# A change to a kernel

A Trainium2 kernel in raw Bass. Each change is traced through the code before it is run; then its result is given, and at the end why.

## The inputs

From the reference program:

~~~python
D_MODEL = 1024
BATCH = 1
SEQ = 256
DEPTH = 2
BLOCK = 128
EPS = 1e-6
NEG = -1e30
MLA_HEADS = 8
MLA_Q_RANK = 256
MLA_KV_RANK = 128
MLA_NOPE = 64
MLA_ROPE = 32
MLA_V = 64
MLA_WIDTH = MLA_HEADS * MLA_V
ROPE_THETA = 10000.0
SWA_HEADS = 8
SWA_KV_HEADS = 2
SWA_GROUP = SWA_HEADS // SWA_KV_HEADS
SWA_HEAD_DIM = 64
SWA_WINDOW = 128
SWA_WIDTH = SWA_HEADS * SWA_HEAD_DIM
SWA_KV_WIDTH = SWA_KV_HEADS * SWA_HEAD_DIM
DIFF_HEADS = 4
DIFF_HEAD_DIM = 64
DIFF_WIDTH = DIFF_HEADS * 2 * DIFF_HEAD_DIM
REL_BUCKETS = 32
REL_MAX_DIST = 128
REL_HEADS = SWA_HEADS + DIFF_HEADS
N_BRANCH = 3
IN_SPLITS = (MLA_Q_RANK, MLA_KV_RANK, MLA_ROPE, MLA_WIDTH,
             SWA_WIDTH, SWA_KV_WIDTH, SWA_KV_WIDTH, SWA_WIDTH,
             DIFF_WIDTH, DIFF_WIDTH, DIFF_WIDTH, DIFF_WIDTH,
             N_BRANCH * D_MODEL)
IN_COLS = sum(IN_SPLITS)
N_EVEN = (DEPTH + 1) // 2
N_ODD = DEPTH // 2
LRU_WIDTH = D_MODEL // 2
LRU_BLOCKS = 8
LRU_BLOCK = LRU_WIDTH // LRU_BLOCKS
TOP_K = 2
def setup_inputs(seed=0):
    out = dict(first_inputs(seed))
    for name, value in second_inputs(seed + 1).items():
        if name != "x":
            out[name + "_2"] = value
    return out
def setup_inputs(seed=0):
    import zlib
    import numpy as np
    out = dict(_drawn_inputs(seed))
    spreads = {}
    factors = {'g_q': 4.65,
     'sink': 8.0,
     'norm_mix_2': 2.936,
     'norm_ffn_2': 2.77,
     'norm_final_2': 8.11,
     'ev_ga_b_2': 8.0,
     'ev_gx_b_2': 8.0,
     'ev_f_b_2': 15.131,
     'od_gate_b_2': 5.156,
     'od_head_norm_2': 4.667}
    for name, (base, spread) in spreads.items():
        noise = np.random.default_rng([zlib.crc32(name.encode()), seed]).standard_normal(out[name].shape)
        drawn = base * np.exp(spread * noise) if base else spread * noise
        out[name] = __import__('jax').numpy.asarray(drawn.astype(out[name].dtype))
    for name, factor in factors.items():
        out[name] = (out[name] * factor).astype(out[name].dtype)
    return out
~~~

## The kernel

This version passes the check below. Parts that the changes do not touch are left out, as marked.

~~~python
from contextlib import ExitStack
import numpy as np
import concourse.bass as bass
from concourse import mybir
F32 = mybir.dt.float32
F32R = mybir.dt.float32r
I32 = mybir.dt.int32
U32 = mybir.dt.uint32
ALU = mybir.AluOpType
ACT = mybir.ActivationFunctionType
AX_X = mybir.AxisListType.X
P = 128
EPS = 1e-6
NEG = -1e30
HEAD = 64
# ... lines 16 to 18 left out
def shape_constants(S):
# ... lines 20 to 41 left out
    chunkmask = ((i // 64 == j // 64) & (j <= i))
# ... lines 43 to 47 left out
    before = (j < i)
    flip = np.eye(P)[::-1]
    iota = np.tile(np.arange(P)[None, :], (P, 1))
    out = dict(ident=np.eye(P), onehot=onehot, window=window, cos=cos, sin=sin, rot=rot, causal=causal,
               chunkmask=chunkmask, restart=restart, pick=pick, before=before,
# ... lines 53 to 57 left out
    def tick(self, sem, *step, by=1):
        self.counts[sem.name] = self.counts.get(sem.name, 0) + by
        self.counts[(sem.name, *step)] = self.counts[sem.name]
        return by
    def when(self, sem, *step):
        return self.known.get((sem.name, *step), 1)
def two_blocks(nc, A, C, out, known):
    _, S, D = A["x"].shape
    L = A["w_in"].shape[0]
    KD, NT = D // P, S // P
    FF = A["ev_ffn_w1_2"].shape[2]
    NE, _, FE = A["od_exp_w1_2"].shape[1:]
    SLOT, RING = 2176, 6
    ticks = Ticks(known)
    tick, when = ticks.tick, ticks.when
# ... lines 73 to 77 left out
    def split(t, *shape):
        if len(shape) == 2:
            return t.rearrange("p (a b) -> p a b", b=shape[1])
        if len(shape) == 3:
            return t.rearrange("p (a b c) -> p a b c", b=shape[1], c=shape[2])
        return t
# ... lines 84 to 87 left out
    BLK = 512
    EHALF, ERING = KD * BLK // 2, 14
    POOL = EHALF * ERING
    PIECE, PIECES = KD * P, 4
# ... lines 92 to 99 left out
    def place(*shape):
        n = int(np.prod(shape))
        t = pool[:, taken[0]:taken[0] + n]
        taken[0] += n
        assert taken[0] <= POOL, taken[0]
        return split(t, *shape)
    expert_ring = pool
    ident = sb("ident", P)
# ... lines 108 to 113 left out
    sq_flat = sb("sq", KD * S, within=dense)
    probs = split(sq_flat, 4, NT, S)
    sq = split(sq_flat, KD, S)
# ... lines 117 to 134 left out
    before, iota = mean[256], mean[128]
# ... lines 136 to 154 left out
    vc = place(NT, 512)
    window_sb = vc[0:12, 0]
    subsq = qn
    ada_sum, ada_product = place(2, S), place(KD, S)
    rot, cos, sin = place(P), place(S), place(S)
    taken[0] = 0
    mask = place(P)
    clog = place(S)
    conv = place(4, S + 3)
    xc, yr = place(4, S), place(4, S)
    qf, kf = place(2, 4, S), place(2, 4, S)
    vf = place(NT, 512)
    rg, ig, ag, ug = place(4, S), place(4, S), place(4, S), place(4, S)
    mixed = place(4, S)
    lru_w = place(2, 4, P)
    flogw = rg.rearrange("p a b -> p (a b)").rearrange("p (k n) -> p k n", k=KD)
    taken[0] = 0
    gq, gk, glog = place(4, S), place(4, S), place(4, S)
# ... lines 173 to 180 stand in the diff
    decay = place(4, 4)
    ERING_FIRST = 8
    assert taken[0] <= (ERING_FIRST - 2) * EHALF
    taken[0] = (ERING_FIRST - 2) * EHALF
    gz, go = place(8, S), place(8, S)
    assert taken[0] <= ERING_FIRST * EHALF
    taken[0] = 0
    hidden = place(4, S)
    silu = place(4, S)
    bank = [ctx.enter_context(nc.psum_tensor(f"bank{i}", [P, 512], F32))[:, :] for i in range(8)]
    vec_at, rows = {}, []
    def vector_rows(name, ap, n, dst):
        vec_at[name] = (len(rows) and rows[-1][3] or 0)
        rows.append((dst, ap, n, vec_at[name] + n))
# ... lines 195 to 197 left out
    NA = rows[-1][3]
    for name in ("g_q", "g_kv", "g_sub", "ev_conv_b_2", "ev_ga_b_2", "ev_gx_b_2", "ev_lambda_2", "od_gate_b_2",
# ... lines 200 to 203 left out
    def vec(name, i, n=1):
        a = vec_at[name] + i
        return vecs[:, a:a + n]
# ... lines 207 to 230 left out
    loaded_gla, loaded_moe = sem("loaded_gla"), sem("loaded_moe")
# ... lines 232 to 235 left out
    psum_ready = sem("psum_ready")
    act_step, dve_step = sem("act_step"), sem("dve_step")
    x_ready, h_ready, sq_ready, rstd_ready = sem("x_ready"), sem("h_ready"), sem("sq_ready"), sem("rstd_ready")
# ... lines 239 to 244 left out
    proj_ready = sem("proj_ready")
    tanh_ready = sem("tanh_ready")
    z_ready, cn_ready, rope_ready = sem("z_ready"), sem("cn_ready"), sem("rope_ready")
# ... lines 248 to 253 left out
    gla_act, gla_dve, gstate_ready = sem("gla_act"), sem("gla_dve"), sem("gstate_ready")
    gscore_ready, go_ready = sem("gscore_ready"), sem("go_ready")
# ... lines 256 to 265 left out
    def item(key, src, shape=None, copies=None):
# ... lines 267 to 270 left out
        at = (n % RING) * SLOT
# ... lines 272 to 281 left out
    for l in range(L):
# ... lines 283 to 290 left out
        for key, a, b in edges:
            if key == "qb":
                for i in range(2):
                    src = cols("w_in", l, a, b)
# ... lines 295 to 298 left out
            elif key == "ckv":
                src = cols("w_in", l, a, b)
# ... lines 301 to 328 left out
    for n, key in enumerate(EVEN_IN):
# ... lines 330 to 332 left out
    NF = FF // 256
    for i in range(NF + 1):
        if i < NF:
            item(("f1", i), cols("ev_ffn_w1_2", 0, 256 * i, 256 * i + 256))
            item(("f3", i), cols("ev_ffn_w3_2", 0, 256 * i, 256 * i + 256))
        if i > 0:
# ... lines 339 to 345 stand in the diff
        item(("odout", i), cols("od_w_out_2", 0, 256 * i, 256 * i + 256))
    item(("router",), cols("od_router_2", 0, 0, NE))
    pieces = [((key,), j) for key in EVEN_IN for j in range(2)] + [(("evout", i), j) for i in range(4) for j in range(2)]
    for i in range(NF + 1):
        if i < NF:
            pieces += [((w, i), j) for j in range(2) for w in ("f1", "f3")]
# ... lines 352 to 354 left out
    piece_no = {pc: n for n, pc in enumerate(pieces)}
    piece_used = {}
    def piece_source(n):
        key, j = pieces[n]
        tile = stream[where[key]][0]
        return tile[:, j] if key[0] == "f2" else tile[:, :, P * j:P * j + P]
    def piece_tiles(n, *shape):
        return [split(t[:, n % PIECES], *shape) for t in (piece_hi, piece_lo)]
    written, freed_at = {}, {}
    def wrote(*key):
        tick(psum_ready, *key)
        return 1
    def psum(eng, *key):
        eng.wait_ge(psum_ready, when(psum_ready, *key))
        return bank[known.get(("bank", *key), 0)]
# ... lines 370 to 376 left out
    SCALE = {"a": float(HEAD + ROPE) ** -0.5, "b": HEAD ** -0.5, "c": HEAD ** -0.5, "f": HEAD ** -0.5}
# ... lines 378 to 381 left out
    CHUNKS = 4
# ... lines 383 to 407 left out
    def at(sem, i, *step, items=0):
# ... lines 409 to 412 left out
    def _(pe):
# ... lines 414 to 416 left out
        def claim(group, key, freed_by, *step):
            n = order[group][turn[group] % 4]
            turn[group] += 1
            if n in busy:
                pe.wait_ge(busy[n][0], busy[n][1])
            busy[n] = (freed_by, when(freed_by, *step))
            ticks.counts[("bank", *key)] = n
            return bank[n]
        def take(*key):
            n = where[key]
            pe.wait_ge(slot_loaded[n % RING], loaded_at[n])
            return stream[n][0]
        def release(*key):
            freed_at[where[key]] = (psum_ready, ticks.counts["psum_ready"])
        def chunk(key, group, freed_by, step, K, left, right, cols=S, rows=P, base=0, fresh=None):
            b = claim(group, key, freed_by, *step)
            for k in range(K):
                if fresh:
                    pe.wait_ge(h_ready, when(h_ready, *fresh, k))
                m = nc.tensor.matmul(b[base:base + rows, 0:cols], left(k), right(k), start=(k == 0), stop=(k == K - 1))
            m.then_inc(psum_ready, wrote(*key))
            return b
        def mean_square(key, n, scale, tile=sq, first=0):
            b = claim("gemm", ("ms", *key), rstd_ready, *key)
            for k in range(n):
                pe.wait_ge(sq_ready, when(sq_ready, *key, k))
                m = nc.tensor.matmul(b[:, 0:S], mean[scale], tile[:, first + k], start=(k == 0), stop=(k == n - 1))
            m.then_inc(psum_ready, wrote("ms", *key))
        def project(slot, key, n, freed_by, src=h, K=KD, first=0, fresh=None):
            for m in range(n):
                chunk((*key, first + m), "gemm", freed_by, (*key, first + m), K,
                      lambda k: slot[:, k, P * m:P * m + P], lambda k: src[:, k], fresh=fresh if m == 0 else None)
        def project_tokens(slot, key, width, freed_by, src=h, K=KD, a=0):
# ... lines 450 to 465 left out
        def project_piece(item_key, j, key, freed_by, fresh=None):
            w = take_piece(item_key, j, KD, P)
            b = claim("gemm", key, freed_by, *key)
            for k in range(KD):
                if fresh:
                    pe.wait_ge(left_ready, when(left_ready, *fresh, k))
                m = product(b[:, 0:S], [t[:, k] for t in w], (left_hi[:, k], left_lo[:, k]), k == 0, k == KD - 1)
            m.then_inc(psum_ready, wrote(*key))
            release_piece(item_key, j)
        def project_tokens_pieces(item_key, key, freed_by):
            for j in range(2):
                take_piece(item_key, j)
            n = piece_no[item_key, 0] % PIECES
            w = [t[:, n:n + 2].rearrange("p j (k n) -> p j k n", k=KD) for t in (piece_hi, piece_lo)]
            b = claim("gemm", key, freed_by, *key)
            for t in range(NT):
                for k in range(KD):
                    m = product(b[:, t * 256:t * 256 + 256],
                                [a[:, k, t * P:t * P + P] for a in (left_hi, left_lo)], [a[:, :, k] for a in w],
                                k == 0, k == KD - 1)
            m.then_inc(psum_ready, wrote(*key))
            for j in range(2):
                release_piece(item_key, j)
# ... lines 489 to 522 left out
        def scores(u):
# ... lines 524 to 533 left out
            for t in range(NT):
                s = b[:, S * t:S * t + S]
                r = slice(HEAD * (i % 2), HEAD * (i % 2) + HEAD)
                tok = slice(P * t, P * t + P)
# ... lines 538 to 557 left out
        def values(u):
# ... lines 559 to 561 left out
            at = {"a": HEAD * i, "b": HEAD * (i // 4), "c": P * (i // 2)}[br]
# ... lines 563 to 596 left out
        for l in range(L):
# ... lines 598 to 676 left out
            slot = [None]
# ... lines 678 to 706 left out
        chunk(("flog",), "gemm", clog_ready, ("flog",), KD, lambda k: flogw[:, k], lambda k: h[:, k],
              fresh=("mix", 0))
        def project_rows(name):
            for c in range(4):
                project_piece((name + "1" * (c // 2),), c % 2, (name, c), proj_ready,
                              fresh=("mix", 0) if (name, c) == ("xr", 0) else None)
# ... lines 713 to 762 left out
        pe.wait_ge(proj_ready, when(proj_ready, "kf", 3))
        pe.wait_ge(clog_rows, when(clog_rows, "all"))
# ... lines 765 to 782 left out
        def clear_sums():
            for n in range(4):
                if 4 + n in busy:
                    pe.wait_ge(*busy.pop(4 + n))
                nc.tensor.matmul(bank[4 + n], zeros_sb[:, 0:P], zeros_sb, start=True, stop=False,
                                 skip_group_check=True)
# ... lines 789 to 797 left out
        def up(i):
            for j in range(2):
                b = claim("gemm", ("up", i, j), hidden_ready, "ffn", i, j)
                for a, name in enumerate(("f1", "f3")):
# ... lines 802 to 807 left out
                    m.then_inc(psum_ready, wrote("up", i, j, a))
                    release_piece((name, i), j)
        up(0)
        for i in range(NF):
            if i + 1 < NF:
                up(i + 1)
            for j in range(2):
                pe.wait_ge(hidden_ready, when(hidden_ready, "parts", i, j))
                m = down(i, j, i == NF - 1 and j == 1)
                m.then_inc(psum_ready, wrote("down", i, j))
                release_piece(("f2", i), j)
# ... lines 819 to 878 stand in the diff
        b = claim("gemm", ("logits",), route_ready, "logits")
        for t in range(NT):
            for k in range(KD):
                if t == 0:
                    pe.wait_ge(h_ready, when(h_ready, "ffn", 1, k))
                m = nc.tensor.matmul(b[:, 8 * t:8 * t + 8], h[:, k, P * t:P * t + P], w[:, k], start=(k == 0),
                                     stop=(k == KD - 1))
        m.then_inc(psum_ready, wrote("logits"))
        release("router")
        for name, src, ready in (("h", h, None), ("x", x, None)):
            for t in range(NT):
                for g in range(2):
                    b = claim("attn", (name + "tok", t, g), tok_ready, name, t, g)
                    for c in range(4):
                        m = nc.tensor.transpose(b[:, P * c:P * c + P], src[:, 4 * g + c, P * t:P * t + P], ident)
                    m.then_inc(psum_ready, wrote(name + "tok", t, g))
        pe.wait_ge(loaded_moe, when(loaded_moe, "all"))
# ... lines 896 to 903 left out
        m.then_inc(psum_ready, wrote("pos"))
# ... lines 905 to 924 left out
        for g, m in gather():
            m.then_inc(psum_ready, wrote("gather", g))
# ... lines 927 to 929 left out
        m.then_inc(item_products, tick(item_products, by=max(span(item_products), 1)))
        ticks.counts[("item_products", "begin")] = ticks.counts["item_products"]
        count = pe.value_load(item_count[0:1, 0:1].bitcast(I32), min_val=NE, max_val=MAXI)
        with pe.Fori(0, count) as i:
            def weights(q, a):
                pe.wait_ge(item_vector, at(item_vector, i, "lo", q))
# ... lines 936 to 994 left out
    def _(act):
        def fetch(s, dst, src, **how):
            act.dma_start(dst, src, **how).then_inc(s, tick(s, by=16))
        for dst, ap, n, end in rows:
# ... lines 999 to 1015 left out
        for dst, name in ((rot, "rot"), (cos, "cos"), (sin, "sin")):
# ... lines 1017 to 1036 left out
        def squares(key, n, src, ready, behind=lambda k: None):
# ... lines 1038 to 1041 left out
        def piece_upper(n):
            if n >= len(pieces):
                return
            i = where[pieces[n][0]]
            act.wait_ge(slot_loaded[i % RING], loaded_at[i])
            if n >= PIECES:
                act.wait_ge(psum_ready, piece_used[n - PIECES])
            src = piece_source(n)
            nc.scalar.activation(piece_tiles(n, *src.shape[1:])[0], src, ACT.Copy)\
                .then_inc(piece_hi_ready, tick(piece_hi_ready, n))
# ... lines 1052 to 1054 left out
        def root(*key, slot=0):
            b = psum(act, "ms", *key)
            nc.scalar.activation(rstd[:, slot], b[:, 0:S], ACT.Sqrt, bias=eps)\
                .then_inc(root_ready, tick(root_ready, *key))
        def copy_out(key, dst, n=S):
            b = psum(act, *key)
            nc.scalar.activation(dst, b[0:dst.shape[0], 0:n], ACT.Copy).then_inc(proj_ready, tick(proj_ready, *key))
        def half_tanh(key, dst):
            b = psum(act, *key)
            nc.scalar.activation(dst, b[:, 0:S], ACT.Tanh, scale=0.5).then_inc(tanh_ready, tick(tanh_ready, *key))
        def exps(u):
# ... lines 1066 to 1068 left out
            src = bank[known.get(("bank", "s", br, l, i), 0)] if br == "a" else None
            for t in range(NT):
                s = src[:, S * t:S * t + S] if br == "a" else sbias[:, n % 2, t]
                m = nc.scalar.activation(probs[:, n % 4, t], s, ACT.Exp, bias=nmx[:, n % 4, t:t + 1],
                                         scale=SCALE["a"] if br == "a" else 1.0, accum_out=den[:, n % 4, t:t + 1])
# ... lines 1074 to 1195 left out
        def lru_gate(g, c):
            b = psum(act, "lru", g, c)
            nc.scalar.activation((rg, ig)[g][:, c], b[:, 0:S], ACT.Tanh, scale=0.5,
                                 bias=halfb[:, 4 * g + c:4 * g + c + 1]).then_inc(lru_act, tick(lru_act, "gate", g, c))
# ... lines 1200 to 1230 left out
        nc.scalar.activation(ug, ug, ACT.Sqrt, scale=-1.0).then_inc(lru_act, tick(lru_act, "root"))
        def fox_exps(i):
# ... lines 1233 to 1238 left out
            m.then_inc(exp_ready, tick(exp_ready, "exp", "f", i))
# ... lines 1240 to 1248 left out
        def fox_v(j):
            b = psum(act, "vf", j)
            nc.scalar.activation(vf[:, :, 256 * j:256 * j + 256], b.rearrange("p (t n) -> p t n", t=NT), ACT.Copy)\
                .then_inc(proj_ready, tick(proj_ready, "vf", j))
# ... lines 1253 to 1273 left out
        for p in range(UP, piece_no[("gq",), 0]):
# ... lines 1275 to 1282 left out
            piece_upper(p + PIECES)
        squares(("mix", 1), KD, x, lambda k: (x_ready, when(x_ready, "ffn", k)))
        root("mix", 1)
        for k in range(KD):
            left_upper(("mix", 1), k, h[:, k], h_ready, when(h_ready, "mix", 1, k))
        act.wait_ge(psum_ready, when(psum_ready, "ms", "mix", 1))
        fetch(loaded_gla, chunkmask, C["chunkmask"])
        fetch(loaded_gla, restart, C["restart"])
# ... lines 1291 to 1317 stand in the diff
                .then_inc(gla_act, tick(gla_act, "enb", hd))
            nc.scalar.activation(decay[:, hd], glog[:, hd, 63:256:64], ACT.Exp).then_inc(gla_act, tick(gla_act, "decay", hd))
            for n in range(CHUNKS):
# ... lines 1321 to 1341 stand in the diff
        fetch(loaded_moe, before, C["before"])
        fetch(loaded_moe, iota, C["iota"])
        ticks.counts[("loaded_moe", "all")] = ticks.counts["loaded_moe"]
        for name, dst in (("h", h_tok), ("x", acc)):
            for t in range(NT):
                for g in range(2):
                    b = psum(act, name + "tok", t, g)
                    nc.scalar.activation(dst[:, t, 512 * g:512 * g + 512], b, ACT.Copy)\
                        .then_inc(tok_ready, tick(tok_ready, name, t, g))
        act.wait_ge(route_ready, when(route_ready, "diff"))
        nc.scalar.activation(route[:, 8:10, 1:2], route[:, 8:10, 0:1], ACT.Exp).then_inc(route_act, tick(route_act, "exp"))
        act.dma_start(norm_row, A["norm_final_2"].partition_broadcast(P)).then_inc(loaded_norm, tick(loaded_norm, by=16))
        GB = (7, 2)
        for g in range(2):
            psum(act, "gather", g)
            m = nc.scalar.activation(xe_hi[:, 4 * g:4 * g + 4].rearrange("p a b -> p (a b)"), bank[GB[g]], ACT.Copy)
            if g == 0:
                m.then_inc(route_act, tick(route_act, "xe0"))
        m.then_inc(item_scalar, tick(item_scalar, by=max(span(item_scalar), 1)))
# ... lines 1361 to 1368 left out
        with act.Fori(0, count) as i:
            for q, (w, blk, half) in enumerate(halves):
                act.wait_ge(expert_loaded[q % ERING], i * (16 * NH // ERING) + 16 * (q // ERING + 1))
                act.wait_ge(item_products, at(item_products, i, "half", q - 3) if q >= 3 else
# ... lines 1373 to 1377 left out
                for step, n in after(q):
                    if step == "hid":
                        act.wait_ge(item_products, at(item_products, i, "half", nth[3, n, 1]))
                        nc.scalar.activation(hid, bank[2 * (n % 2)], ACT.Silu)\
                            .then_inc(item_scalar, tick(item_scalar, "silu", n))
                    elif step == "hT":
                        act.wait_ge(item_products, at(item_products, i, "turned", n))
                        nc.scalar.activation(hT_hi.rearrange("p a b -> p (a b)"), bank[6], ACT.Copy)\
                            .then_inc(item_scalar, tick(item_scalar, "hT", n))
                    elif step == "gateT":
                        act.wait_ge(item_products, at(item_products, i, "gateT"))
                        nc.scalar.activation(gateT, bank[7][:, 0:S], ACT.Copy)\
                            .then_inc(item_scalar, tick(item_scalar, "gateT"))
                    elif step == "xe":
                        for g in range(2):
                            act.wait_ge(item_products, at(item_products, i, "gather", g))
                            nc.scalar.activation(xe_hi[:, 4 * g:4 * g + 4].rearrange("p a b -> p (a b)"), bank[GB[g]],
                                                 ACT.Copy).then_inc(item_scalar, tick(item_scalar, "xe", g))
# ... lines 1396 to 1402 left out
        nc.scalar.activation(ssum, ssum, ACT.Sqrt, scale=1.0 / D, bias=eps).then_inc(last_scalar, tick(last_scalar, "root"))
    @block.vector
    def _(dve):
        V = nc.vector
        def link(m):
            m.then_inc(dve_step, tick(dve_step))
            dve.wait_ge(dve_step, ticks.counts["dve_step"])
# ... lines 1410 to 1422 left out
        V.tensor_copy(vecs[:, 0:NA + NB], b[:, 0:NA + NB]).then_inc(vecs_ready, tick(vecs_ready, "all"))
# ... lines 1424 to 1475 left out
        def gate(name, dst, *key):
            dve.wait_ge(tanh_ready, when(tanh_ready, name, *key))
            V.scalar_tensor_tensor(dst, dst, 1.0, bank_of(name, *key)[:, 0:S], ALU.add, ALU.mult)\
                .then_inc(z_ready, tick(z_ready, name, *key))
        def stats(u):
# ... lines 1481 to 1483 left out
            src = b.rearrange("p (t k) -> p t k", t=NT)
            if br != "a":
                for t in range(NT):
                    bias = table[:, i if br == "b" else 8 + i // 2, P * (1 - t):P * (1 - t) + S]
# ... lines 1488 to 1490 left out
                src = sbias[:, n % 2]
# ... lines 1492 to 1548 left out
        for l in range(L):
# ... lines 1550 to 1601 left out
            for n, br in enumerate("abc"):
                for c in range(KD):
                    b = psum(dve, "wo" + br, l, c)
                    dst = h[:, c] if br == "a" else tmp[:, c % 2]
# ... lines 1606 to 1619 left out
        def piece_lower(n):
            if n >= len(pieces):
                return
            dve.wait_ge(piece_hi_ready, when(piece_hi_ready, n))
            src = piece_source(n)
            hi, lo = piece_tiles(n, *src.shape[1:])
            V.tensor_tensor(lo, src, hi.bitcast(F32), ALU.subtract).then_inc(piece_ready, tick(piece_ready, n))
            freed_at[where[pieces[n][0]]] = (piece_ready, ticks.counts["piece_ready"])
# ... lines 1628 to 1631 left out
        def normed(key, weights, parts=False):
# ... lines 1633 to 1653 left out
        V.scalar_tensor_tensor(tmp[:, 0], clog, -1.0, clog, ALU.mult, ALU.max).then_inc(clog_ready, tick(clog_ready, "abs"))
# ... lines 1655 to 1667 left out
        V.tensor_scalar(tmp[:, 0], tmp[:, 0], 1.0, None, ALU.add).then_inc(clog_ready, tick(clog_ready, "one"))
# ... lines 1669 to 1704 left out
        def fox_normalise(i):
            n = i % 4
            p = probs[:, n].rearrange("p a b -> p (a b)")
            dve.wait_ge(exp_ready, when(exp_ready, "exp", "f", i))
# ... lines 1709 to 1738 left out
        for p in range(UP, piece_no[("gq",), 0]):
# ... lines 1740 to 1752 left out
            piece_lower(p + PIECES)
        def add_sums(name, *key):
            dve.wait_ge(psum_ready, when(psum_ready, *key))
            for c in range(KD):
                V.tensor_tensor(x[:, c], bank[4 + c // 2][:, S * (c % 2):S * (c % 2) + S], x[:, c], ALU.add)\
                    .then_inc(x_ready, tick(x_ready, name, c))
# ... lines 1759 to 1770 stand in the diff
        dve.wait_ge(loaded_gla, when(loaded_gla, "all"))
# ... lines 1772 to 1814 stand in the diff
        V.tensor_copy(route[:, 0:2, 0:8], b[:, 0:16].rearrange("p (t e) -> p t e", e=8))\
            .then_inc(route_ready, tick(route_ready, "logits"))
        dve.wait_ge(route_ready, when(route_ready, "logits"))
        for t in range(NT):
            link(V.max(route[:, 2 + t, 0:8], route[:, t, 0:8]))
# ... lines 1820 to 1823 left out
        dve.wait_ge(route_act, when(route_act, "exp"))
# ... lines 1825 to 1846 left out
        dve.wait_ge(loaded_moe, when(loaded_moe, "all"))
# ... lines 1848 to 1853 left out
        V.tensor_scalar(second, b[:, 16:24], float(P), None, ALU.is_gt)\
            .then_inc(pos_ready, tick(pos_ready, "all"))
        dve.wait_ge(pos_ready, when(pos_ready, "all"))
# ... lines 1857 to 1879 left out
        m.then_inc(item_vector, tick(item_vector, by=max(span(item_vector), 1)))
# ... lines 1881 to 1886 left out
            V.tensor_tensor(a, bank[(2, 3, 6, 7)[r]], a, ALU.add).then_inc(sem, tick(sem, "add", r))
# ... lines 1888 to 1933 left out
    def _(pool_engine):
# ... lines 1935 to 1957 left out
        pool_engine.wait_ge(psum_ready, when(psum_ready, "ms", "sub", L - 1, 3))
        n = where[("flog",)]
        pool_engine.wait_ge(slot_loaded[n % RING], loaded_at[n])
        G.tensor_copy(flogw.rearrange("p k (a b) -> p k a b", b=8),
                      stream[n][0].unsqueeze(2).broadcast_to([P, KD, P // 8, 8]))\
            .then_inc(flog_spread, tick(flog_spread, "all"))
        freed_at[n] = (flog_spread, ticks.counts["flog_spread"])
        pool_engine.wait_ge(psum_ready, when(psum_ready, "ms", "mix", 0))
        G.memset(lru_w, 0.0).then_inc(lru_pool, tick(lru_pool, "cleared"))
        pool_engine.wait_ge(proj_ready, when(proj_ready, "yr", 3))
# ... lines 1968 to 1977 left out
        pool_engine.wait_ge(clog_sum, when(clog_sum, "all"))
        for e in range(2):
            own = 64 - 64 * e
            for dst, r, scale in ((qf, own, 1.0 / SCALE["f"]), (kf, own + 32, -1.0 / SCALE["f"])):
                G.tensor_scalar(dst[r:r + 32, e], clog[r:r + 32].unsqueeze(1).broadcast_to([32, 4, S]), scale, None,
                                ALU.mult).then_inc(clog_rows, tick(clog_rows, "all"))
                pool_engine.wait_ge(clog_rows, ticks.counts["clog_rows"])
    @block.sync
    def _(sp):
        sp.dma_start(xin, A["x"][0].rearrange("(t p) d -> p t d", p=P)).then_inc(x_in, tick(x_in, "x", by=16))
        sp.dma_start(ident, C["ident"]).then_inc(x_in, tick(x_in, "ident", by=16))
        w13 = {w: A[f"od_exp_w{w}_2"].rearrange("l e (a k p) f -> (l e) a p k f", a=2, p=P) for w in (1, 3)}
        w2 = A["od_exp_w2_2"].rearrange("l e (a k p) n -> (l e) a p k n", k=2, p=P)
        def load(e, q):
            w, blk, half = halves[q]
            dst = ring_slot(q)
            if w == 2:
                src, dst = w2[e, 2 * blk + half], split(dst, 2, D)
            else:
                src, dst = w13[w][e, half][:, :, BLK * blk:BLK * blk + BLK], split(dst, 4, BLK)
            sp.dma_start(dst, src).then_inc(expert_loaded[q % ERING], 16)
        sp.wait_ge(loaded_rows, when(loaded_rows, "all"))
        for n, (_, copies) in enumerate(stream):
            if n >= RING:
# ... lines 2002 to 2008 stand in the diff
        for q in range(ERING - 2, ERING):
            load(0, q)
        sp.wait_ge(route_ready, when(route_ready, "items"))
        count = sp.value_load(item_count[0:1, 0:1].bitcast(I32), min_val=NE, max_val=MAXI)
        def expert(i):
            return sp.value_load(item_expert[0:1, bass.ds(i, 1)].bitcast(I32), min_val=0, max_val=NE - 1)
        with sp.Fori(0, count - 1) as i:
            e, following = expert(i), expert(i + 1)
            for q in range(NH):
                sp.wait_ge(item_vector, at(item_vector, i, "lo", q))
# ... lines 2019 to 2023 left out
        for q in range(NH - ERING):
            sp.wait_ge(item_vector, at(item_vector, count, "lo", q, items=-1))
            load(e, q + ERING)
        for t in range(NT):
            sp.wait_ge(last_vector, when(last_vector, "out", t))
            sp.dma_start(out[0, P * t:P * t + P, :], acc[:, t]).then_inc(stored, tick(stored, by=16))
        sp.wait_ge(stored, ticks.counts["stored"])
# ... lines 2031 to 2054 left out
~~~

## The check

Each version is built for the chip and then run in the instruction-level simulator with its race detector on. The run must end, and the outputs must be finite and agree with the reference within bounds. A version can fail by a data race, a semaphore race, a deadlock, NaN or inf, wrong values, a read of memory that it has not written, or a refusal by the build. The simulator fills memory that was never written with NaN and refuses most reads of bytes that still belong to an earlier tile.

## Change 1, to the kernel above

~~~diff
--- before.py
+++ after.py
@@ -173,8 +173,8 @@
     gv = place(NT, 1024)
     qdec, kintra, kstate = place(4, S), place(4, S), place(4, S)
     kstate_t = place(4, NT, P)
-    gscore = place(2, P)
-    gstate = place(4, S)
+    gscore = place(4, NT, P)
+    gstate = split(pool[:, 0:3 * 4 * S], 3, 4, S)
     chunkmask, restart = place(P), place(S)
     w2lr = place(512)
     lr = place(S)
@@ -339,7 +339,7 @@
             item(("f2", i - 1), A["ev_ffn_w2_2"][0][256 * i - 256:256 * i].rearrange("(k p) n -> p k n", p=P))
     ODD_IN = ["gq", "gq1", "gk", "gk1", "gv", "gv1", "gv2", "gv3", "gg", "gg1", "gg2", "gg3"]
     for n, key in enumerate(ODD_IN):
-        if key == "gv":
+        if key == "gq":
             item(("lr",), cols("od_w_in_2", 0, 3072, 3088))
         item((key,), cols("od_w_in_2", 0, 256 * n, 256 * n + 256))
     for i in range(4):
@@ -819,60 +819,92 @@
         for n in range(4):
             busy[4 + n] = (x_ready, when(x_ready, "ffn", 2 * n + 1))
         mean_square(("mix", 1), KD, 1024)
+        w = take("lr")
+        chunk(("lr",), "gemm", proj_ready, ("lr",), KD, lambda k: w[:, k], lambda k: h[:, k], rows=16, fresh=("mix", 1))
+        release("lr")
         for name in ("gq", "gk"):
             for c in range(4):
                 project_piece((name + "1" * (c // 2),), c % 2, (name, c), proj_ready,
                               fresh=("mix", 1) if (name, c) == ("gq", 0) else None)
-        w = take("lr")
-        chunk(("lr",), "gemm", proj_ready, ("lr",), KD, lambda k: w[:, k], lambda k: h[:, k], rows=16)
-        release("lr")
-        project_tokens_pieces(("gv",), ("gv", 0), proj_ready)
-        pe.wait_ge(proj_ready, when(proj_ready, "lr"))
-        pe.wait_ge(loaded_gla, when(loaded_gla, "all"))
-        for c in range(4):
-            chunk(("glog", c), "gemm", gla_act, ("glog", c), 1, lambda k: w2lr[0:16, P * c:P * c + P],
-                  lambda k: lr[0:16, :])
-        for j in range(1, 4):
-            project_tokens_pieces(("gv" + str(j),), ("gv", j), proj_ready)
-        for hd in range(4):
-            pe.wait_ge(gla_dve, when(gla_dve, "kstate", hd))
-            b = claim("gemm", ("kst", hd), gla_act, "kst", hd)
+                if (name, c) == ("gq", 0):
+                    pe.wait_ge(proj_ready, when(proj_ready, "lr"))
+                    pe.wait_ge(loaded_gla, when(loaded_gla, "all"))
+                    for d in range(4):
+                        chunk(("glog", d), "gemm", gla_act, ("glog", d), 1, lambda k: w2lr[0:16, P * d:P * d + P],
+                              lambda k: lr[0:16, :])
+        for j in range(4):
+            project_tokens_pieces(("gv" + str(j) * (j > 0),), ("gv", j), proj_ready)
+        def turn_keys(p):
+            pe.wait_ge(gla_dve, when(gla_dve, "kstate", 2 * p + 1))
+            b = claim("gemm", ("kst", p), gla_act, "kst", p)
+            for n in range(4):
+                m = nc.tensor.transpose(b[:, P * n:P * n + P],
+                                        kstate[:, 2 * p + n // 2, P * (n % 2):P * (n % 2) + P], ident)
+            m.then_inc(psum_ready, wrote("kst", p))
+        def chunk_scores(p):
+            b = claim("gemm", ("gs", p), gscore_ready, p)
+            for n in range(4):
+                hd, tok = 2 * p + n // 2, slice(P * (n % 2), P * (n % 2) + P)
+                m = nc.tensor.matmul(b[:, P * n:P * n + P], kintra[:, hd, tok], qdec[:, hd, tok], start=True, stop=True)
+            m.then_inc(psum_ready, wrote("gs", p))
+        def chunk_states(p):
+            pe.wait_ge(gla_act, when(gla_act, "kst", p))
+            for n in range(CHUNKS - 1):
+                t, r = n // 2, slice(64 * (n % 2), 64 * (n % 2) + 64)
+                b = claim("gemm", ("gst", p, n), gstate_ready, p, n)
+                for e in range(2):
+                    hd = 2 * p + e
+                    m = nc.tensor.matmul(b[:, S * e:S * e + S], kstate_t[r, hd, t], gv[r, t, S * hd:S * hd + S],
+                                         start=True, stop=True)
+                m.then_inc(psum_ready, wrote("gst", p, n))
+        def head_outputs(hd):
+            b = claim("attn", ("go", hd), gla_act, "o", hd)
+            pe.wait_ge(gscore_ready, when(gscore_ready, hd // 2))
             for t in range(NT):
-                m = nc.tensor.transpose(b[:, P * t:P * t + P], kstate[:, hd, P * t:P * t + P], ident)
-            m.then_inc(psum_ready, wrote("kst", hd))
-            pe.wait_ge(gla_act, when(gla_act, "kst", hd))
-            o2 = [claim("attn", ("go", hd, e), gla_act, "o", hd, e) for e in range(2)]
-            for t in range(NT):
-                tok = slice(P * t, P * t + P)
-                b = claim("gemm", ("gs", hd, t), gscore_ready, hd, t)
-                nc.tensor.matmul(b[:, 0:P], kintra[:, hd, tok], qdec[:, hd, tok], start=True, stop=True)\
-                    .then_inc(psum_ready, wrote("gs", hd, t))
-                project_piece(("gg" + ["", "1", "2", "3"][hd],), t, ("gg", 2 * hd + t), z_ready)
-                pe.wait_ge(gscore_ready, when(gscore_ready, hd, t))
                 for e in range(2):
-                    nc.tensor.matmul(o2[e][:, tok], gv[:, t, S * hd + P * e:S * hd + P * e + P],
-                                     gscore[:, t], start=True, stop=False, skip_group_check=True)
-                for q in range(2):
-                    n = 2 * t + q
-                    if n > 0:
-                        pe.wait_ge(gstate_ready, when(gstate_ready, hd, n - 1))
-                        for e in range(2):
-                            m = nc.tensor.matmul(o2[e][:, 64 * n:64 * n + 64], gstate[:, hd, P * e:P * e + P],
-                                                 qdec[:, hd, 64 * n:64 * n + 64], start=False, stop=True,
-                                                 skip_group_check=True)
-                            if n == CHUNKS - 1:
-                                m.then_inc(psum_ready, wrote("go", hd, e))
-                    if n < CHUNKS - 1:
-                        r = slice(64 * q, 64 * q + 64)
-                        b = claim("gemm", ("gst", hd, n), gstate_ready, hd, n)
-                        nc.tensor.matmul(b[:, 0:S], kstate_t[r, hd, t], gv[r, t, S * hd:S * hd + S],
-                                         start=True, stop=True).then_inc(psum_ready, wrote("gst", hd, n))
+                    at = S * e + P * t
+                    nc.tensor.matmul(b[:, at:at + P], gv[:, t, S * hd + P * e:S * hd + P * e + P], gscore[:, hd, t],
+                                     start=True, stop=False, skip_group_check=True)
+                    for n in range(max(2 * t, 1), 2 * t + 2):
+                        pe.wait_ge(gstate_ready, when(gstate_ready, hd // 2, n - 1))
+                        tok = slice(S * e + 64 * n, S * e + 64 * n + 64)
+                        m = nc.tensor.matmul(b[:, tok], gstate[:, n - 1, hd, P * e:P * e + P],
+                                             qdec[:, hd, 64 * n:64 * n + 64], start=False, stop=True,
+                                             skip_group_check=True)
+            m.then_inc(psum_ready, wrote("go", hd))
+        def gate_piece(c):
+            project_piece(("gg" + ["", "1", "2", "3"][c // 2],), c % 2, ("gg", c), z_ready)
+        turn_keys(0)
+        chunk_scores(0)
+        gate_piece(0)
+        chunk_states(0)
+        gate_piece(1)
+        turn_keys(1)
+        chunk_scores(1)
+        head_outputs(0)
+        head_outputs(1)
+        gate_piece(2)
+        chunk_states(1)
+        gate_piece(3)
+        for hd in range(2):
             mean_square(("gla", hd), 2, 256, first=2 * hd)
-        for c in range(8):
-            pe.wait_ge(go_ready, when(go_ready, "y", c))
+        head_outputs(2)
+        head_outputs(3)
+        gate_piece(4)
+        gate_piece(5)
+        for hd in range(2, 4):
+            mean_square(("gla", hd), 2, 256, first=2 * hd)
+        gate_piece(6)
+        gate_piece(7)
         for i in range(4):
             w = take("odout", i)
-            project(w, ("odout",), 2, x_ready, first=2 * i, src=go)
+            for j in range(2):
+                b = claim("gemm", ("odout", 2 * i + j), x_ready, "odout", 2 * i + j)
+                for k in range(KD):
+                    if i == j == 0:
+                        pe.wait_ge(go_ready, when(go_ready, "y", k))
+                    m = nc.tensor.matmul(b[:, 0:S], w[:, k, P * j:P * j + P], go[:, k], start=(k == 0), stop=(k == KD - 1))
+                m.then_inc(psum_ready, wrote("odout", 2 * i + j))
             release("odout", i)
         mean_square(("ffn", 1), KD, 1024)
         w = take("router")
@@ -1291,27 +1323,17 @@
         fetch(loaded_gla, w2lr[0:16, :], A["od_gate_w2_2"][0])
         ticks.counts[("loaded_gla", "all")] = ticks.counts["loaded_gla"]
         GQ, GV, GG = (piece_no[(key,), 0] for key in ("gq", "gv", "gg"))
-        for i, (name, dst) in enumerate((("gq", gq), ("gk", gk))):
-            for c in range(4):
-                copy_out((name, c), dst[:, c])
-                piece_upper(GQ + 4 * i + c + PIECES)
         copy_out(("lr",), lr[0:16, :])
+        def key_row(name, c):
+            copy_out((name, c), (gq if name == "gq" else gk)[:, c])
+            piece_upper(GQ + 4 * (name == "gk") + c + PIECES)
         def values_out(j):
             b = psum(act, "gv", j)
             nc.scalar.activation(gv[:, :, 256 * j:256 * j + 256], b.rearrange("p (t n) -> p t n", t=NT), ACT.Copy)\
                 .then_inc(proj_ready, tick(proj_ready, "gv", j))
             for n in range(2):
                 piece_upper(GV + 2 * j + n + PIECES)
-        values_out(0)
-        for c in range(4):
-            b = psum(act, "glog", c)
-            nc.scalar.activation(glog[:, c], b[:, 0:S], ACT.Identity, bias=vec("od_gate_b_2", c))\
-                .then_inc(gla_act, tick(gla_act, "glog", c))
-        act.wait_ge(gla_dve, when(gla_dve, "abs"))
-        nc.scalar.activation(kintra, kintra, ACT.Exp, scale=-1.0).then_inc(gla_act, tick(gla_act, "exp"))
-        act.wait_ge(gla_dve, when(gla_dve, "one"))
-        nc.scalar.activation(kintra, kintra, ACT.Ln).then_inc(gla_act, tick(gla_act, "ln"))
-        for hd in range(4):
+        def head_decays(hd):
             act.wait_ge(gla_dve, when(gla_dve, "b", hd))
             nc.scalar.activation(qdec[:, hd], glog[:, hd], ACT.Exp).then_inc(gla_act, tick(gla_act, "eb", hd))
             nc.scalar.activation(kintra[:, hd], glog[:, hd], ACT.Exp, scale=-1.0)\
@@ -1321,21 +1343,58 @@
                 nc.scalar.activation(kstate[:, hd, 64 * n:64 * n + 64], glog[:, hd, 64 * n:64 * n + 64], ACT.Exp,
                                      scale=-1.0, bias=glog[:, hd, 64 * n + 63:64 * n + 64])\
                     .then_inc(gla_act, tick(gla_act, "es", hd))
+        key_row("gq", 0)
+        for c in range(4):
+            b = psum(act, "glog", c)
+            nc.scalar.activation(glog[:, c], b[:, 0:S], ACT.Identity, bias=vec("od_gate_b_2", c))\
+                .then_inc(gla_act, tick(gla_act, "glog", c))
+        key_row("gq", 1)
+        act.wait_ge(gla_dve, when(gla_dve, "abs"))
+        nc.scalar.activation(kintra, kintra, ACT.Exp, scale=-1.0).then_inc(gla_act, tick(gla_act, "exp"))
+        key_row("gq", 2)
+        act.wait_ge(gla_dve, when(gla_dve, "one"))
+        nc.scalar.activation(kintra, kintra, ACT.Ln).then_inc(gla_act, tick(gla_act, "ln"))
+        key_row("gq", 3)
+        key_row("gk", 0)
+        for hd in range(4):
+            head_decays(hd)
             if hd < 3:
-                values_out(hd + 1)
-        for hd in range(4):
-            b = psum(act, "kst", hd)
-            nc.scalar.activation(kstate_t[:, hd].rearrange("p a b -> p (a b)"), b[:, 0:S], ACT.Copy)\
-                .then_inc(gla_act, tick(gla_act, "kst", hd))
+                key_row("gk", hd + 1)
+        for j in range(4):
+            values_out(j)
+        def keys_out(p):
+            b = psum(act, "kst", p)
+            nc.scalar.activation(kstate_t[:, 2 * p:2 * p + 2].rearrange("p a b c -> p (a b c)"), b, ACT.Copy)\
+                .then_inc(gla_act, tick(gla_act, "kst", p))
+        def gate_out(c):
+            half_tanh(("gg", c), gz[:, c])
+            piece_upper(GG + c + PIECES)
+        def head_out(hd):
+            b = psum(act, "go", hd)
+            m = nc.scalar.activation(sq[:, 2 * hd:2 * hd + 2].rearrange("p a b -> p (a b)"), b, ACT.Square)
             for e in range(2):
-                half_tanh(("gg", 2 * hd + e), gz[:, 2 * hd + e])
-                piece_upper(GG + 2 * hd + e + PIECES)
-            for e in range(2):
-                b = psum(act, "go", hd, e)
-                nc.scalar.activation(sq[:, 2 * hd + e], b[:, 0:S], ACT.Square)\
-                    .then_inc(sq_ready, tick(sq_ready, "gla", hd, e))
-                nc.scalar.activation(go[:, 2 * hd + e], b[:, 0:S], ACT.Copy).then_inc(gla_act, tick(gla_act, "o", hd, e))
-            root("gla", hd, slot=hd)
+                by = tick(sq_ready, "gla", hd, e)
+            m.then_inc(sq_ready, 2)
+            nc.scalar.activation(go[:, 2 * hd:2 * hd + 2].rearrange("p a b -> p (a b)"), b, ACT.Copy)\
+                .then_inc(gla_act, tick(gla_act, "o", hd))
+        keys_out(0)
+        gate_out(0)
+        gate_out(1)
+        keys_out(1)
+        head_out(0)
+        head_out(1)
+        gate_out(2)
+        gate_out(3)
+        root("gla", 0, slot=0)
+        root("gla", 1, slot=1)
+        head_out(2)
+        head_out(3)
+        gate_out(4)
+        gate_out(5)
+        root("gla", 2, slot=2)
+        root("gla", 3, slot=3)
+        gate_out(6)
+        gate_out(7)
         squares(("ffn", 1), KD, x, lambda k: (x_ready, when(x_ready, "odout", k)))
         root("ffn", 1)
         act.wait_ge(psum_ready, when(psum_ready, "ms", "ffn", 1))
@@ -1759,12 +1818,13 @@
         add_sums("ffn", "down", NF - 1, 1)
         normed(("mix", 1), lambda k: vec("norm_mix_2", 8 + k), parts=True)
         GQ, GV, GG = (piece_no[(key,), 0] for key in ("gq", "gv", "gg"))
-        for n in range(10):
-            piece_lower(GQ + n + PIECES)
+        piece_lower(GQ + PIECES)
         dve.wait_ge(gla_act, when(gla_act, "glog", 3))
         V.scalar_tensor_tensor(kintra, glog, -1.0, glog, ALU.mult, ALU.max).then_inc(gla_dve, tick(gla_dve, "abs"))
+        piece_lower(GQ + 1 + PIECES)
         dve.wait_ge(gla_act, when(gla_act, "exp"))
         V.tensor_scalar(kintra, kintra, 1.0, None, ALU.add).then_inc(gla_dve, tick(gla_dve, "one"))
+        piece_lower(GQ + 2 + PIECES)
         dve.wait_ge(gla_act, when(gla_act, "ln"))
         link(V.scalar_tensor_tensor(kstate, glog, 0.0, kintra, ALU.min, ALU.subtract))
         link(V.tensor_scalar(kstate, kstate, 1.0 / 16.0, None, ALU.mult))
@@ -1772,43 +1832,70 @@
         for hd in range(4):
             V.tensor_tensor_scan(glog[:, hd], restart, kstate[:, hd], 0.0, ALU.mult, ALU.add)\
                 .then_inc(gla_dve, tick(gla_dve, "b", hd))
-        dve.wait_ge(proj_ready, when(proj_ready, "gk", 3))
+        piece_lower(GQ + 3 + PIECES)
+        piece_lower(GQ + 4 + PIECES)
         for hd in range(4):
             dve.wait_ge(gla_act, when(gla_act, "es", hd))
             V.scalar_tensor_tensor(qdec[:, hd], gq[:, hd], float(P) ** -0.5, qdec[:, hd], ALU.mult, ALU.mult)
+            dve.wait_ge(proj_ready, when(proj_ready, "gk", hd))
             V.tensor_tensor(kintra[:, hd], gk[:, hd], kintra[:, hd], ALU.mult)
             V.tensor_tensor(kstate[:, hd], gk[:, hd], kstate[:, hd], ALU.mult)\
                 .then_inc(gla_dve, tick(gla_dve, "kstate", hd))
-            for n in range(2 * (hd < 3)):
-                piece_lower(GV + 2 * hd + 2 + n + PIECES)
-        for hd in range(4):
-            for n in range(CHUNKS):
-                if n % 2 == 0:
-                    b = psum(dve, "gs", hd, n // 2)
-                    V.tensor_tensor(gscore[:, n // 2], b[:, 0:P], chunkmask, ALU.mult)\
-                        .then_inc(gscore_ready, tick(gscore_ready, hd, n // 2))
-                    if n:
-                        gate("gg", gz[:, 2 * hd], 2 * hd)
-                        piece_lower(GG + 2 * hd + PIECES)
-                if n == CHUNKS - 1:
-                    continue
-                b = psum(dve, "gst", hd, n)
+            if hd < 3:
+                piece_lower(GQ + 5 + hd + PIECES)
+        for n in range(8):
+            piece_lower(GV + n + PIECES)
+        def mask_scores(p):
+            b = psum(dve, "gs", p)
+            V.tensor_tensor(gscore[:, 2 * p:2 * p + 2].rearrange("p a b c -> p (a b) c"),
+                            b.rearrange("p (a c) -> p a c", a=4), chunkmask.unsqueeze(1).broadcast_to([P, 4, P]), ALU.mult)\
+                .then_inc(gscore_ready, tick(gscore_ready, p))
+        def carry_states(p):
+            for n in range(CHUNKS - 1):
+                b = psum(dve, "gst", p, n)
                 if n == 0:
-                    m = V.tensor_copy(gstate[:, hd], b[:, 0:S])
+                    m = V.tensor_copy(gstate[:, 0, 2 * p:2 * p + 2].rearrange("p a b -> p (a b)"), b)
                 else:
-                    dve.wait_ge(gstate_ready, when(gstate_ready, hd, n - 1))
-                    m = V.scalar_tensor_tensor(gstate[:, hd], gstate[:, hd], decay[:, hd, n:n + 1], b[:, 0:S],
-                                               ALU.mult, ALU.add)
-                m.then_inc(gstate_ready, tick(gstate_ready, hd, n))
-            gate("gg", gz[:, 2 * hd + 1], 2 * hd + 1)
-            piece_lower(GG + 2 * hd + 1 + PIECES)
+                    dve.wait_ge(gstate_ready, when(gstate_ready, p, n - 1))
+                    for e in range(2):
+                        hd = 2 * p + e
+                        m = V.scalar_tensor_tensor(gstate[:, n, hd], gstate[:, n - 1, hd], decay[:, hd, n:n + 1],
+                                                   b[:, S * e:S * e + S], ALU.mult, ALU.add)
+                m.then_inc(gstate_ready, tick(gstate_ready, p, n))
+        def gated(c):
+            gate("gg", gz[:, c], c)
+            piece_lower(GG + c + PIECES)
+        def head_norm(hd):
             r = inverse_root("gla", hd, slot=hd)
-            dve.wait_ge(gla_act, when(gla_act, "o", hd, 1))
+            dve.wait_ge(gla_act, when(gla_act, "o", hd))
             for e in range(2):
                 c = 2 * hd + e
-                link(V.scalar_tensor_tensor(go[:, c], go[:, c], vec("od_head_norm_2", c), r, ALU.mult, ALU.mult))
+                m = V.scalar_tensor_tensor(go[:, c], go[:, c], vec("od_head_norm_2", c), r, ALU.mult, ALU.mult)
+            link(m)
+        def head_gate(hd):
+            for c in (2 * hd, 2 * hd + 1):
+                dve.wait_ge(z_ready, when(z_ready, "gg", c))
                 V.scalar_tensor_tensor(go[:, c], go[:, c], 0.5, gz[:, c], ALU.mult, ALU.mult)\
                     .then_inc(go_ready, tick(go_ready, "y", c))
+        mask_scores(0)
+        gated(0)
+        carry_states(0)
+        gated(1)
+        mask_scores(1)
+        gated(2)
+        carry_states(1)
+        gated(3)
+        for hd in range(2):
+            head_norm(hd)
+            head_gate(hd)
+        gated(4)
+        gated(5)
+        head_norm(2)
+        head_gate(2)
+        head_norm(3)
+        gated(6)
+        gated(7)
+        head_gate(3)
         residual("odout")
         normed(("ffn", 1), lambda k: vec("norm_ffn_2", 8 + k))
         b = psum(dve, "logits")
@@ -2002,7 +2089,7 @@
                 sp.wait_ge(*freed_at[n - RING])
             for tile, src in copies:
                 sp.dma_start(tile, src).then_inc(slot_loaded[n % RING], 16)
-        sp.wait_ge(psum_ready, when(psum_ready, "ms", "gla", 3))
+        sp.wait_ge(psum_ready, when(psum_ready, "gg", KD - 1))
         for q in range(ERING - 2):
             load(0, q)
         sp.wait_ge(psum_ready, when(psum_ready, "odout", KD - 1))
~~~

### Trace

1. Hunks in order.
   - Placement: `gscore` grows to (4, NT, P), and `gstate` becomes a view of pool columns 0..3071.
   - Stream: item `lr` moves ahead of `gq`.
   - PE: `lr` first, `glog` after gq 0, heads paired in `kst`/`gs`/`gst`, both output halves in one `go` bank, `gg` pieces interleaved, `odout` waiting per k.
   - ACT: `key_row`, `head_decays`, `values_out`, `keys_out`, `gate_out`, `head_out` in a new order; `sq_ready` rises by 2.
   - DVE: `piece_lower` calls spread out, then `mask_scores`, `carry_states`, `gated`, `head_norm`, `head_gate`.
   - SP: the first expert loads wait for `"gg", KD - 1`.

2. Space. Columns: gq 0, gk 1024, glog 2048, gv 3072, qdec 5120, kintra 6144, kstate 7168, kstate_t 8192, gscore 9216, chunkmask 10240, restart 10368, w2lr 10624, lr 11136, decay 11392 to 11408. The limit is 6 × 2048 = 12288, so the assert holds; gz still starts at 12288, with go behind it.

3. Does the `gstate` overlay destroy live data? Plane 0 lies on gq, plane 1 on gk, plane 2 on glog. The first write is `carry_states(0)`. The gq and gk readers are the four-head DVE loop; PE waits in `turn_keys(p)` for `"kstate", 2 * p + 1` of that loop, and DVE waits for the pair's `"gst"` from PE before it writes gstate. ACT reads glog in `head_decays`; the last is the fourth `"es"` of head 3, and DVE has passed `when(gla_act, "es", 3)`, the latest count under that key. `decay` is written before `"es"` on ACT. The scan writes to glog precede all of this. No live bytes remain.

4. Does the moved `lr` starve the six-slot ring? The tail is f1, f3, f2, f2, lr, gq, gq1, gk, gk1, gv, gv1. With distance 6, gq1 waits for the last f1, gk for the last f3, gk1 and gv for the last two f2, and gv1 for lr. The FFN tail converts pieces GQ..GQ+3, needing only gq and gq1; f1 was converted earlier in piece order. lr is released before gq 0. Later, router waits for gg2, freed by `gated(1)`. No cycle.

5. Front section. PE claims gemm banks for ms, lr, gq 0, glog 0..3, gq 1 and so on. glog 1 reuses the ms bank, glog 2 lr's and glog 3 gq 0's, if the group's four-entry order is followed. ACT copies lr, then gq 0, then serves glog, so each release precedes its need. `chunk(("lr",)...)` waits for every `h_ready` k. `w2lr` is covered by the `loaded_gla` wait, `lr` by its `proj_ready` wait.

6. Piece conversion. `key_row` raises GQ+4..GQ+11 and `values_out` GQ+12..GQ+19.
   - DVE lowers GQ+4, +5, +6 around abs, one, ln, then +7 and +8, then +9, +10, +11 after heads 0..2, then +12..+19.
   - First trip: GQ+4 upper needs gq 0 done. Middle: GQ+8 upper sits in `key_row("gk", 0)`, before `head_decays(0)`; gk 0 needs GQ+4 lower, already passed.
   - GQ+9 upper needs gk 1, which needs GQ+5 lower, issued after abs. Last: GQ+19 needs gv 3, which needs GQ+14 and +15, raised by `values_out(1)`.
   - Gate pieces GG+4..GG+7 come from `gate_out`/`gated` 0..3. No wait points at itself.

7. Could qdec read gq before it arrives? DVE takes the `"es", hd` wait first; ACT issued all four gq copies before `head_decays(0)` and runs FIFO. gk has its own wait. Closed.

8. Paired section on gemm banks, called B0..B3 in claim order: kst0 B0, gs0 B1, gg0 B2, gst00 B3, gst01 B0, gst02 B1, gg1 B2, kst1 B3, gs1 B0, gg2 B1, gst10 B2, gst11 B3, gst12 B0, gg3 B1, ms0 B2, ms1 B3, gg4 B0, gg5 B1, ms2 B2, ms3 B3, gg6 B0, gg7 B1.
   - gst02 needs gscore 0, DVE's first action. gg1 needs z 0, from `gated(0)` after ACT `gate_out(0)`. kst1, gs1, gg2 need the three states of pair 0.
   - gst10 needs z 1, before `mask_scores(1)`. gst12 needs gscore 1. gg3 needs z 2, after ACT's `head_out(0)` and `head_out(1)`; PE issued both head outputs before gg2.
   - ms2 needs rstd of head 0, from `head_norm(0)`, behind `root("gla", 0)`. gg6 needs z 4; ACT does gate_out 4 and 5 before root 2. The three orders agree.

9. Does one bank for both output halves lose partial sums? The Trainium skill's PSUM page says a first matmul clears the written bits of the whole bank in its quadrants, but not the data. In `head_outputs`, (t=0, e=0) starts columns 0..127 and at once adds n=1 on 64..127. Then e=1 starts 256..383 and adds 320..383. The last trip starts 384..511 and adds n=2 and n=3. No older range is accumulated into after a later start. The `gs` and `gst` matmuls are complete in one step.

10. State indices: plane n is plane n-1 times `decay[:, hd, n]` plus gst n, and chunk n reads plane n-1. That is the former recurrence. The waits on `(hd // 2, n - 1)` follow the 512-wide copy of both heads for plane 0, and for planes 1 and 2 the e=1 instruction, the last on an in-order queue.

11. `sq_ready` ticks twice and increments by 2 at once; waits for c+1 or c+2 both pass only after the whole Square. The Square covers 512 columns, laid out S*e + token, matching `sq` and `go`. Earlier sq reads ended before ACT's ms wait. Multi-count compute increments already appear as `by=max(span(...), 1)`, though the span values are left out.

12. DVE operands: `mask_scores` takes one PSUM input and a broadcast SBUF mask, both [P, 4, P]; the copy is 512 wide. Each uses at most one PSUM tensor, as the PSUM page requires. `head_norm` links after its second write, and FIFO order covers the first; `head_gate` waits for both z values.

13. Expert loads over the pool: gg 7 is PE's last piece product, after ms 3 and all reads of gstate, gv, qdec, gscore. DVE's decay and chunkmask reads fed those matmuls. go and gz belong to the last two loads, which still wait for odout. `ring_slot` is left out; the former wait implied gg 7 too, so nothing is released earlier.

14. `odout` k waits `go_ready` "y", k; ticks run c = 0..7 in order, and later tiles follow on the same queue. The keys match the previous `project` keys.

15. Forecast: no fault found. The riskiest access is the plane 2 write over glog, closed by `dve.wait_ge(gla_act, when(gla_act, "es", hd))` at hd = 3. Residual risk lies in the left-out helpers. A pass is expected.

Verdict before the run: it passes the check (chance of passing: 88 in 100).

### Result

The version passed the check. It also gave the right result on a Trainium2 chip.

## Why change 1 passed

A near version failed with a data race:

~~~text
RaceCondition: Single-core race (core 0)
READ(pool) without proper synchronization with prior op WRITE(pool) which is DVE instruction #1127, but this READ is only synchronized with DVE instructions through #1126.
Prior Instruction I-11214 : DVE TensorScalarPtr wait:S[tanh_ready]>=79 out=[dt.float32@pool_set+13824:[[28672, 128], [1, 256]]] in=[dt.float32@pool_set+13824:[[28672, 128], [1, 256]], 1, dt.float32@bank2_set:[[512, 128], [1, 256]]] op0=AluOpType.add reverse0=False op1=AluOpType.mult reverse1=False apply_transpose=False is_tensor_scalar_addr=False is_scalar_tensor_tensor=True is_tensor_tensor_scan=False negate_second_output=False  update:S[z_ready]++1
[cut]
~~~

From that version to this one:

~~~diff
--- before.py
+++ after.py
@@ -861,15 +861,15 @@
             b = claim("attn", ("go", hd), gla_act, "o", hd)
             pe.wait_ge(gscore_ready, when(gscore_ready, hd // 2))
-            for e in range(2):
-                for t in range(NT):
-                    tok = slice(S * e + P * t, S * e + P * t + P)
-                    nc.tensor.matmul(b[:, tok], gv[:, t, S * hd + P * e:S * hd + P * e + P], gscore[:, hd, t],
+            for t in range(NT):
+                for e in range(2):
+                    at = S * e + P * t
+                    nc.tensor.matmul(b[:, at:at + P], gv[:, t, S * hd + P * e:S * hd + P * e + P], gscore[:, hd, t],
                                      start=True, stop=False, skip_group_check=True)
-            for n in range(1, CHUNKS):
-                pe.wait_ge(gstate_ready, when(gstate_ready, hd // 2, n - 1))
-                for e in range(2):
-                    tok = slice(S * e + 64 * n, S * e + 64 * n + 64)
-                    m = nc.tensor.matmul(b[:, tok], gstate[:, n - 1, hd, P * e:P * e + P],
-                                         qdec[:, hd, 64 * n:64 * n + 64], start=False, stop=True, skip_group_check=True)
+                    for n in range(max(2 * t, 1), 2 * t + 2):
+                        pe.wait_ge(gstate_ready, when(gstate_ready, hd // 2, n - 1))
+                        tok = slice(S * e + 64 * n, S * e + 64 * n + 64)
+                        m = nc.tensor.matmul(b[:, tok], gstate[:, n - 1, hd, P * e:P * e + P],
+                                             qdec[:, hd, 64 * n:64 * n + 64], start=False, stop=True,
+                                             skip_group_check=True)
             m.then_inc(psum_ready, wrote("go", hd))
         def gate_piece(c):
@@ -1875,4 +1875,5 @@
         def head_gate(hd):
             for c in (2 * hd, 2 * hd + 1):
+                dve.wait_ge(z_ready, when(z_ready, "gg", c))
                 V.scalar_tensor_tensor(go[:, c], go[:, c], 0.5, gz[:, c], ALU.mult, ALU.mult)\
                     .then_inc(go_ready, tick(go_ready, "y", c))
~~~

The place that the message reports is the last gate on DVE. `gated(6)` and `gated(7)` write `gz` in place, and `head_gate(3)` reads it straight afterwards on the same engine. In this version `dve.wait_ge(z_ready, when(z_ready, "gg", c))` stands before each read.

The near version lacked that line. Its message names a DVE write with `z_ready` as update at pool column 13824. `gz` starts at 12288, so (13824 − 12288) / 256 = 6, which is `gz[:, 6]`. The reader was synchronized only through #1126 while the write is #1127. That fits the `link(m)` ending `head_norm(3)`, issued just before `gated(6)`. The reading instruction is cut. In the printed code `gz` is read after its gate only in `head_gate`, so the reader of `gz[:, 6]` is `head_gate(3)` at c = 6.

Gates 0 to 5 were each followed by a later `head_norm` link before their reads; gates 6 and 7 were not.

The other hunk mends a second fault, which the message does not report. The near `head_outputs` issued all four `start=True` matmuls of the bank before any state matmul. By the PSUM page the last start, on columns 384..511, clears the written bits of the other columns. The state matmuls on 64..255 and 320..383 would then overwrite the score product instead of adding to it.

The rule for the reported race stands in the message and in the Trainium skill's VectorE page: the drain between operations does not make a same-engine read after a write safe, and a semaphore does. The state overlay, bank order and piece waits also hold as printed. This version gave the right result on the chip; the near version on a chip: not run.

The trace in hindsight. The forecast was right. Step 12 covers the reported race with "`head_gate` waits for both z values", the line the near version lacked, and step 9 covers the order of starts that the near version had wrong. Step 15 ranked the plane 2 write over glog as riskiest instead. The recount agrees: placement ends at 11408 of 12288, `router` waits for gg2, pieces run GQ+4 to GQ+19, and no later start precedes an accumulation into an older range. Step 5 rests on the left-out `order`, and step 13 on the left-out `ring_slot`, for which slots the last two loads take. The pass settles both in the simulator, and the chip run agrees with it.

To carry over. When in-place gate writes on VectorE are reordered around a normalisation that ends in a semaphore wait, check for each read whether a wait on its own write, or on a later instruction of that engine, still stands between them, above all for the last pair.
